# A change to a kernel

A Trainium2 kernel in Tile. Each change is traced through the code before it is run; then its result is given, and at the end why.

## The reference

~~~python
import numpy as np
def setup_inputs():
    batch, m, k, n = 16, 512, 512, 512
    return {
        "a": np.random.randn(batch, k, m).astype(np.float32),
        "b": np.random.randn(batch, n, k).astype(np.float32),
    }
def reference(a: np.ndarray, b: np.ndarray) -> np.ndarray:
    return np.matmul(a.transpose(0, 2, 1), b.transpose(0, 2, 1)).astype(np.float32)
import numpy as _np_drawn
_drawn = setup_inputs
def setup_inputs():
    _np_drawn.random.seed(27415084)
    return _drawn()
~~~

## The kernel

This version passes the check below.

~~~python
from contextlib import ExitStack
import concourse.bass as bass
import concourse.tile as tile
from concourse import bass_utils, mybir
from concourse.masks import make_identity
from concourse._compat import with_exitstack
@with_exitstack
def kernel_body(
    ctx: ExitStack,
    tc: tile.TileContext,
    a: bass.AP,
    b: bass.AP,
    out: bass.AP,
):
    nc = tc.nc
    P = 128
    B, K, M = a.shape
    _, N, _ = b.shape
    KO = K // P
    KJ = KO // 2
    MO = M // P
    NR = 2 * N // P
    assert B % 2 == 0 and B > 8
    f32 = mybir.dt.float32
    cdt = mybir.dt.bfloat16
    a_v = a.rearrange("b (ki ko) m -> b ki ko m", ko=KO)
    b_v = b.rearrange("(p g) (ni r) k -> p (g ni) r k", g=2, r=NR)
    out_v = out.rearrange("b (mi mo) n -> b mi mo n", mo=MO)
    LOADS = 4
    PAIRS = 3
    OUTS = 5
    LAG = 3
    TAIL = 3
    H = B // 2
    STORED = H - (H - OUTS) + 1
    stored = tc.alloc_semaphore("stored")
    all_stored = nc.gpsimd.alloc_register("all_stored")
    with tc.tile_critical(sync_engine=nc.gpsimd.engine):
        sb = lambda name, shape, dt: ctx.enter_context(nc.sbuf_tensor(name, shape, dt))
        ps = lambda name, shape, dt: ctx.enter_context(nc.psum_tensor(name, shape, dt))
        sem = tc.alloc_semaphore
        a_sb = [sb(f"a_sb{s}", [P, KO, M], f32) for s in range(LOADS)]
        b_sb = [sb(f"b_sb{s}", [P, NR, K], f32) for s in range(PAIRS)]
        o_sb = [sb(f"o_sb{s}", [P, 2, MO, N], f32) for s in range(OUTS)]
        a_bf = [sb(f"a_bf{s}", [P, KO, M], cdt) for s in range(2)]
        b_bf = sb("b_bf", [P, NR, K], cdt)
        bt_sb = [sb(f"bt_sb{s}", [P, KJ, N], f32) for s in range(2)]
        identity = sb("identity", [P, P], f32)
        bt_ps = ps("bt_ps", [P, KJ, NR, P], f32)
        o_ps = [ps(f"o_ps{s}", [P, MO // 2, N], f32) for s in range(2)]
        a_in = [sem(f"a_in{s}") for s in range(LOADS)]
        b_in = [sem(f"b_in{s}") for s in range(PAIRS)]
        o_out = [sem(f"o_out{s}") for s in range(OUTS)]
        turned = sem("turned")
        summed = sem("summed")
        last_go = sem("last_go")
        half_go = sem("half_go")
        id_go = sem("id_go")
        bc_go = sem("bc_go")
        bt_go = sem("bt_go")
        ac_go = sem("ac_go")
        od_go = sem("od_go")
        oa_go = sem("oa_go")
        def store(eng, j, part=slice(0, 2)):
            eng.dma_start(
                out_v[2 * j + part.start:2 * j + part.stop].rearrange("b p mo n -> p b mo n"),
                o_sb[j % OUTS][:, part],
            ).then_inc(o_out[j % OUTS] if j + OUTS < H else stored, 16)
        def run_sp(sp):
            for i in range(B):
                if i == 0:
                    sp.dma_start(a_sb[0][:], a_v[0]).then_inc(a_in[0], 16)
                for p in ([0] if i == 0 else [(i + 1) // 2] if i % 2 and i + 1 < B else []):
                    if p >= PAIRS:
                        sp.wait_ge(turned, p - PAIRS + 1)
                    sp.dma_start(b_sb[p % PAIRS][:], b_v[p]).then_inc(b_in[p % PAIRS], 16)
                s, use = i % LOADS, i // LOADS
                if use:
                    sp.wait_ge(summed, MO * (i - LOADS) + 1)
                if i % 2 == 0 and i // 2 >= OUTS:
                    sp.wait_ge(o_out[i // 2 % OUTS], 16 * (i // 2 // OUTS))
                if i:
                    sp.dma_start(a_sb[s][:], a_v[i]).then_inc(a_in[s], 16)
            for j in range(H - TAIL, H - 1):
                sp.wait_ge(summed, MO * (2 * j + 2) + 3)
                store(sp, j)
            sp.wait_ge(summed, MO * (B - 1) + 1)
            sp.wait_ge(half_go, 1)
            store(sp, H - 1, slice(0, 1))
            sp.wait_ge(last_go, 3)
            store(sp, H - 1, slice(1, 2))
        def run_pool(pool):
            pool.sem_inc(od_go, 1)
            pool.sem_inc(oa_go, 1)
            pool.memset(identity[:], 0.0).then_inc(id_go, 1)
            pool.wait_ge(id_go, 1)
            pool.affine_select(
                out=identity[:],
                in_=identity[:],
                compare_op=mybir.AluOpType.not_equal,
                fill=1.0,
                base=0,
                pattern=[[-1, P]],
                channel_multiplier=1,
            ).then_inc(id_go, 1)
            pool.reg_mov(all_stored, 16 * STORED)
        def cast_a(act, i):
            s = i % LOADS
            act.wait_ge(a_in[s], 16 * (i // LOADS + 1))
            act.copy(a_bf[i % 2][:], a_sb[s][:]).then_inc(ac_go, 1)
        def copy_out(eng, i, rm, go):
            q = rm if isinstance(rm, int) else rm.stop - 1
            eng.wait_ge(summed, MO * i + q + 1)
            copy = eng.copy if eng is nc.scalar else eng.tensor_copy
            h = q // 2
            p = rm - 2 * h if isinstance(rm, int) else slice(None)
            copy(o_sb[i // 2 % OUTS][:, i % 2, rm, :], o_ps[h][:, p, :]).then_inc(go, 1)
        def run_dve(dve):
            def cast_b(p, h):
                n = 3 if h and p + 1 == H else 1
                r = slice(h * NR // 2, (h + 1) * NR // 2)
                dve.wait_ge(b_in[p % PAIRS], 16 * (p // PAIRS + 1))
                dve.tensor_copy(b_bf[:, r, :], b_sb[p % PAIRS][:, r, :]).then_inc(bc_go, n)
            def turn(p, g):
                if g == 0:
                    dve.wait_ge(turned, p + 1)
                dve.tensor_copy(
                    bt_sb[g][:].rearrange("p j (ni r) -> p j ni r", r=NR),
                    bt_ps[:].rearrange("p j r (g ni) -> p g j ni r", g=2)[:, g],
                ).then_inc(bt_go, 1)
            cast_b(0, 0)
            cast_b(0, 1)
            turn(0, 0)
            for p in range(H):
                if p + 1 < H:
                    cast_b(p + 1, 0)
                copy_out(dve, 2 * p, slice(0, 2), od_go)
                turn(p, 1)
                if p + 1 < H:
                    cast_b(p + 1, 1)
                    copy_out(dve, 2 * p + 1, slice(0, 2), od_go)
                    turn(p + 1, 0)
            copy_out(dve, B - 1, slice(0, 2), last_go)
        def run_act(act):
            cast_a(act, 0)
            for i in range(B - 1):
                cast_a(act, i + 1)
                copy_out(act, i, slice(2, 4), oa_go)
                j, odd = divmod(i - LAG, 2)
                if odd and 0 <= j < H - TAIL:
                    store(act, j)
            act.drain().then_inc(half_go, 1)
            copy_out(act, B - 1, 2, last_go)
            copy_out(act, B - 1, 3, last_go)
        def run_pe(pe):
            def take(s, n=1):
                pe.wait_ge(s, n).then_inc(s, -n)
            def turn(h):
                take(bc_go)
                w = b_bf[:].bitcast(f32).rearrange("p r (pk j) -> p r j pk", j=KJ)
                for j in range(KJ):
                    for r in range(h * NR // 2, (h + 1) * NR // 2):
                        last = pe.transpose(bt_ps[:, j, r, :], w[:, r, j, :], identity[:])
                if h:
                    last.then_inc(turned, 1)
            def half(x, h):
                a_r = a_bf[x][:].rearrange("p rk (pm rm) -> p rk rm pm", rm=MO)
                bt_h = bt_sb[x][:].bitcast(cdt).rearrange("p j (n h) -> p j h n", h=2)
                if h == 0:
                    if x == 0:
                        take(bt_go)
                    take(ac_go)
                take((od_go, oa_go)[h])
                for q in range(2):
                    for rk in range(KO):
                        last = pe.matmul(
                            o_ps[h][:, q, :],
                            a_r[:, rk, 2 * h + q, :],
                            bt_h[:, rk // 2, rk % 2, :],
                            start=(rk == 0),
                            stop=(rk == KO - 1),
                        )
                    last.then_inc(summed, 1)
            pe.wait_ge(id_go, 2)
            turn(0)
            turn(1)
            with pe.Fori(0, H) as _i:
                half(0, 0)
                half(0, 1)
                take(bt_go)
                turn(0)
                half(1, 0)
                turn(1)
                half(1, 1)
        run_sp(nc.sync)
        run_pool(nc.gpsimd)
        run_dve(nc.vector)
        run_act(nc.scalar)
        run_pe(nc.tensor)
    nc.gpsimd.wait_ge(stored, nc.gpsimd.snap(all_stored))
_INS = ['a', 'b']
_OUTS = [((16, 512, 512), 'float32')]
def kernel(**inputs):
    import numpy as _np
    import concourse.bacc as _bacc
    import concourse.tile as _tile
    from concourse import mybir as _mybir
    from concourse.bass_utils import run_bass_kernel_spmd as _run
    nc = _bacc.Bacc("TRN2", target_bir_lowering=False, num_devices=1)
    arrays, args = {}, []
    for name in _INS:
        a = _np.ascontiguousarray(inputs[name])
        if a.dtype.kind in "iu":
            a = a.astype(_np.int64)
        arrays[f"in_{name}_dram"] = a
        args.append(nc.dram_tensor(f"in_{name}_dram", a.shape, _mybir.dt.from_np(a.dtype), kind="ExternalInput").ap())
    for i, (shape, dtype) in enumerate(_OUTS):
        dt = _mybir.dt.from_np(_np.dtype(dtype))
        args.append(nc.dram_tensor(f"out_{i}_dram", shape, dt, kind="ExternalOutput").ap())
    with _tile.TileContext(nc) as tc:
        kernel_body(tc, *args)
    r = _run(nc, [arrays], core_ids=[0])
    got = tuple(r.results[0][f"out_{i}_dram"] for i in range(len(_OUTS)))
    return got[0]
~~~

## The check

Each version is built for the chip and then run in the instruction-level simulator with its race detector on. The run must end, and the outputs must be finite and agree with the reference within bounds. A version can fail by a data race, a semaphore race, a deadlock, NaN or inf, wrong values, a read of memory that it has not written, or a refusal by the build. The simulator fills memory that was never written with NaN and refuses most reads of bytes that still belong to an earlier tile. Tile gives a tile its slot at its first write; tiles of one tag take their slots in the order in which the code first writes them, while other ready work may be reordered; a deadlock over slots is found when the kernel is built. The race detector takes semaphore waits and drains, with what follows from them, as order. Queue order serves between TensorE's matmuls and transposes, except in the row-tile case below; on another engine it does not order a compute instruction's write after an earlier compute instruction's read, whatever the distance. It also counts as data races, when nothing orders them, two engines on one PSUM bank and 32-partition quadrant, reads included; two matmuls from different row tiles of one tiling mode into one bank and quadrant; and two Pool instructions in which different Q7 cores both read or both write the same 16 partitions, the cores being counted from each operand's start partition. A wait on an engine's compute instruction covers its earlier compute instructions. Most reads of SBUF or PSUM bytes last written under another tensor's name are refused, padding included.

## Change 1, to the kernel above

~~~diff
--- before.py
+++ after.py
@@ -35,11 +35,16 @@
     STORED = H - (H - OUTS) + 1
     stored = tc.alloc_semaphore("stored")
     all_stored = nc.gpsimd.alloc_register("all_stored")
+    a_in0 = tc.alloc_semaphore("a_in0")
+    with nc.sbuf_tensor("a_first", [P, KO, M], f32) as a_first:
+        first = nc.sync.dma_start(a_first[:], a_v[0]).then_inc(a_in0, 16)
+    tc.no_tile_sem_insts.add(first.ins.name)
     with tc.tile_critical(sync_engine=nc.gpsimd.engine):
         sb = lambda name, shape, dt: ctx.enter_context(nc.sbuf_tensor(name, shape, dt))
         ps = lambda name, shape, dt: ctx.enter_context(nc.psum_tensor(name, shape, dt))
         sem = tc.alloc_semaphore
         a_sb = [sb(f"a_sb{s}", [P, KO, M], f32) for s in range(LOADS)]
+        print("DBG", a_first, a_sb[0], [ (k, getattr(a_first,k,None)) for k in dir(a_first) if 'addr' in k or 'off' in k])
         b_sb = [sb(f"b_sb{s}", [P, NR, K], f32) for s in range(PAIRS)]
         o_sb = [sb(f"o_sb{s}", [P, 2, MO, N], f32) for s in range(OUTS)]
         a_bf = [sb(f"a_bf{s}", [P, KO, M], cdt) for s in range(2)]
@@ -48,7 +53,7 @@
         identity = sb("identity", [P, P], f32)
         bt_ps = ps("bt_ps", [P, KJ, NR, P], f32)
         o_ps = [ps(f"o_ps{s}", [P, MO // 2, N], f32) for s in range(2)]
-        a_in = [sem(f"a_in{s}") for s in range(LOADS)]
+        a_in = [a_in0] + [sem(f"a_in{s}") for s in range(1, LOADS)]
         b_in = [sem(f"b_in{s}") for s in range(PAIRS)]
         o_out = [sem(f"o_out{s}") for s in range(OUTS)]
         turned = sem("turned")
@@ -68,8 +73,6 @@
             ).then_inc(o_out[j % OUTS] if j + OUTS < H else stored, 16)
         def run_sp(sp):
             for i in range(B):
-                if i == 0:
-                    sp.dma_start(a_sb[0][:], a_v[0]).then_inc(a_in[0], 16)
                 for p in ([0] if i == 0 else [(i + 1) // 2] if i % 2 and i + 1 < B else []):
                     if p >= PAIRS:
                         sp.wait_ge(turned, p - PAIRS + 1)
~~~

### Trace

1. The hunks, in order.
 - Hunk 1 allocates semaphore `a_in0`, opens SBUF tensor `a_first` `[128, 4, 512]` f32, issues `first`, a DMA from `a_v[0]` on SP with +16 on `a_in0`, closes the tensor's context, and adds the instruction's name to `tc.no_tile_sem_insts`. All of this precedes the critical section.
 - The same hunk adds a `print` after the `a_sb` list.
 - Hunk 2 builds `a_in` as `[a_in0]` plus three new semaphores.
 - Hunk 3 deletes the load of `a_sb[0]` at `i == 0` from `run_sp`.

2. Shapes of the new DMA. With B=16, K=M=N=512: KO=4, KJ=2, MO=4, NR=8, H=8. `a_v[0]` is `[128, 4, 512]` f32 in DRAM and `a_first` is the same shape in SBUF, with 128 partitions and 8 KiB each. SP issues a plain f32 copy with no cast, which HWDGE permits. The operand is legal.

3. Does the space still suffice if `a_first` takes its own bytes? `a_sb` 4×8=32 KiB, `b_sb` 3×16=48, `o_sb` 5×16=80, `a_bf` 2×4=8, `b_bf` 8, `bt_sb` 2×4=8, `identity` 0.5. That makes 184.5 KiB, or 192.5 with `a_first` kept. The Trainium skill's SBUF page gives about 208 KiB usable, so the space closes on either placement.

4. Semaphore counts on slot 0. `first` gives 16. `cast_a(act, 0)` waits `a_in[0]` ≥ 16. At i=4, SP issues `a_sb[0]` from `a_v[4]` with +16, giving 32, and `cast_a(act, 4)` waits for 32. At i=8 and i=12 the values are 48 and 64. The deleted load carried exactly the increment that `first` now carries. The list still has four entries. No wait loses its increment.

5. Can two loads be in flight on `a_in0` at once, so that the wait for 16 is met by a mixture? The i=4 load follows `sp.wait_ge(summed, MO * (i - LOADS) + 1)`, which is `summed` ≥ 1. That needs a matmul of batch 0, which needs `take(ac_go)`, which needs the cast of slot 0 after the full 16. The i=4 load is ordered behind the first one and its reader, which closes the question of a mixed count.

6. Who writes `a_sb[0]` before its first read? In `run_sp`, trip i=0 now issues only `b_sb[0]`; the remaining A load is guarded by `if i:`. Trips 1, 2 and 3 write `a_sb[1]`, `a_sb[2]` and `a_sb[3]`. Trip 4 is the first write under the name `a_sb0`, and by step 5 it waits for a matmul on batch 0. The first read is `act.copy(a_bf[i % 2][:], a_sb[s][:])` with i=0 and s=0, after `a_in[0]` ≥ 16. So that read comes before any write named `a_sb0`, on every schedule.

7. Could `a_first` stand in for `a_sb[0]`? `with nc.sbuf_tensor("a_first", ...)` frees the tensor on exit, and `sb("a_sb0", ...)` is the next allocation of the same size.
 - If the allocator reuses the address, the right numbers lie there, but they were last written under the name `a_first`. The check refuses most reads of bytes last written under another tensor's name.
 - If the address differs, `a_sb[0]` was never written and holds the simulator's NaN.
 Nothing aliases the two names: `a_first` occurs afterwards only in the `print`. Both branches end in a bad read of `a_sb[0]` by ScalarE.

8. Does anything stop the run before that read? The `print` formats Python objects and emits no instruction. What `tc.no_tile_sem_insts` does in the builder is not in the printed lines; a refusal there is not shown. ScalarE's first instruction needs only `first` to land, and no other engine holds SP's DMA. No wait cycle appears: PE awaits `bc_go`, DVE awaits `b_in[0]`, and SP supplies `b_sb[0]` without a wait.

9. Races around the new access. The write of `a_first` and ScalarE's read are ordered by `a_in0` ≥ 16. If the addresses coincide, the i=4 rewrite is ordered after the read through `ac_go` and `summed`. Slots 1 to 3 and their semaphores are untouched. No data race is found ahead of the read.

10. Weighing. The load's count, size and order all agree with the old code; what changed is the tensor that owns the bytes. `cast_a(act, 0)` reads `a_sb0` when no instruction has written it under that name, whichever address was given. This is certain on every schedule and comes at ScalarE's first copy, ahead of any output comparison. The forecast is a refused read of stale or unwritten memory. The residual doubt is whether the simulator accepts a coinciding address, or the builder objects earlier to the instruction outside the critical section.

Verdict before the run: it reads memory that it has not written, or goes out of bounds (chance of passing: 7 in 100).

### Result

The version read memory that it had not written, or went out of bounds.

~~~text
RuntimeError: Attempt to read data for sbuf tensor a_sb0 (id: 7) accessed memory that's potentially conflicting with
  - a_first (line 39, id: 6)
~~~

## Trying a fix

Steps 6 and 7 found it; the message settles the coinciding-address branch: `a_sb0` (id 7) is read over bytes of `a_first` (line 39, id 6). The repair must keep one tensor open and give it to slot 0, leaving the early DMA in place.

~~~diff
--- before.py
+++ after.py
@@ -37,6 +37,6 @@
     all_stored = nc.gpsimd.alloc_register("all_stored")
     a_in0 = tc.alloc_semaphore("a_in0")
-    with nc.sbuf_tensor("a_first", [P, KO, M], f32) as a_first:
-        first = nc.sync.dma_start(a_first[:], a_v[0]).then_inc(a_in0, 16)
+    a_first = ctx.enter_context(nc.sbuf_tensor("a_first", [P, KO, M], f32))
+    first = nc.sync.dma_start(a_first[:], a_v[0]).then_inc(a_in0, 16)
     tc.no_tile_sem_insts.add(first.ins.name)
     with tc.tile_critical(sync_engine=nc.gpsimd.engine):
@@ -44,5 +44,5 @@
         ps = lambda name, shape, dt: ctx.enter_context(nc.psum_tensor(name, shape, dt))
         sem = tc.alloc_semaphore
-        a_sb = [sb(f"a_sb{s}", [P, KO, M], f32) for s in range(LOADS)]
+        a_sb = [a_first] + [sb(f"a_sb{s}", [P, KO, M], f32) for s in range(1, LOADS)]
         print("DBG", a_first, a_sb[0], [ (k, getattr(a_first,k,None)) for k in dir(a_first) if 'addr' in k or 'off' in k])
         b_sb = [sb(f"b_sb{s}", [P, NR, K], f32) for s in range(PAIRS)]
~~~

The early DMA, the first cast and the later loads of slot 0 now name one tensor, which stays allocated until the kernel body ends. Four A slots remain, so the total is still 184.5 KiB, and the counts on `a_in0` stay 16 to 64. The new risk is that Tile sees one tensor on both sides of the critical section's start and wants a dependency on an instruction listed in `no_tile_sem_insts`. That doubt is moderate; a pass is likelier. Chance of passing: 77 in 100.

The patched version was refused by the build.

~~~text
AssertionError: I-365: dep I-55 has no proc
  line 223, in kernel: with _tile.TileContext(nc) as tc:
~~~

### A second try, on top of the first

The stale read no longer shows, but the first patch fell short: the build now refuses before any simulation, so one tensor for slot 0 is untested in the run. The message says that I-365 has dependency I-55, which has no proc. I-55 is likely the DMA `first`, and I-365 likely belongs to the critical section. With `a_first` written outside and read by `cast_a(act, 0)` inside, Tile records a dependency on it; `tc.no_tile_sem_insts.add(first.ins.name)` likely left that DMA without a processor to wait on. With two names no such dependency arose. One repair is an early DMA that Tile can order after by its issue alone. A small critical section on SP supplies that, while `a_in0` still carries the data's arrival.

~~~diff
--- before.py
+++ after.py
@@ -38,6 +38,6 @@
     a_in0 = tc.alloc_semaphore("a_in0")
     a_first = ctx.enter_context(nc.sbuf_tensor("a_first", [P, KO, M], f32))
-    first = nc.sync.dma_start(a_first[:], a_v[0]).then_inc(a_in0, 16)
-    tc.no_tile_sem_insts.add(first.ins.name)
+    with tc.tile_critical(sync_engine=nc.sync.engine):
+        nc.sync.dma_start(a_first[:], a_v[0]).then_inc(a_in0, 16)
     with tc.tile_critical(sync_engine=nc.gpsimd.engine):
         sb = lambda name, shape, dt: ctx.enter_context(nc.sbuf_tensor(name, shape, dt))
~~~

The main section already leaves stores in flight at its end and waits for `stored` afterwards, so a section with only the DMA should likewise end at its issue. The main section can then depend on a known SP section, and ScalarE still waits for `a_in0` at 16 before reading. Counts and space do not change. The risk is how Tile joins two sections, or an objection to the open semaphore between them; a pass is likelier. Chance of passing: 72 in 100.

The patched version passed the check.

The run confirms that the patched version builds and passes; it was not run on a chip. One tensor now owns slot 0's bytes, which cures the fault. The patch gives up the `tc.no_tile_sem_insts` line. Whether the main section waits for the DMA's issue or its data is not shown, and the tries' account of that line, of the dependencies that Tile records and of the section's end guessed at left-out lines. The leftover `print("DBG", ...)` could go.

## Why change 1 failed

The deciding rule is the check's: most reads of bytes last written under another tensor's name are refused. Before the change, `sp.dma_start(a_sb[0][:], a_v[0])` wrote the same tensor that the first cast read, inside the one critical section.

The first patch met a second rule, in the build: an instruction on which Tile records a dependency needs a processor to be waited on. Removing the `no_tile_sem_insts` line and placing the DMA in its own critical section met it. The two were not tested apart, so that the exemption took the processor away stays likely.

A chip keeps no tensor names. If the ranges coincide in the failing version, the batch 0 bytes lie there, and the wait for 16 on `a_in0` covers their landing, since the Trainium skill's DMA page says the full 16 means that all data has landed. Only the checker then objects. The code is nevertheless fragile: a different placement would leave `a_sb[0]` unwritten in whole or in part, and the patch removes that dependence on placement.

The trace in hindsight. Steps 6 and 7 decided the case, and they hold. The first result settles step 7's fork as to overlap: the ranges overlap. That they coincide fully is likely, since no addresses are printed. It also settles step 10's doubt, because the checker does not accept the overlap and the builder did not object first.

Step 8 left the effect of `tc.no_tile_sem_insts` open. The first try's refusal makes that line the likely obstacle once both sides name one tensor, and the patched version builds without it. No message names the instruction that step 10 gives as the reader.

To carry over. When a load is hoisted ahead of the block that allocates its buffer, check that the first reader uses the very tensor the load wrote, and that the block can depend on the hoisted instruction; a matching semaphore count, shape or reused address does not meet the check's rule on tensor names.
